# A change to a kernel

A Trainium2 kernel in Tile. Each change is traced through the code before it is run; then its result is given, and at the end why.

## The inputs

From the reference program:

~~~python
D_MODEL = 1024
BATCH = 1
SEQ = 256
DEPTH = 2
GRID_W = 64
CTX_LEN = 256
ATT_HEADS = 8
ATT_KV_HEADS = 2
ATT_HEAD_DIM = 64
ATT_GROUP = ATT_HEADS // ATT_KV_HEADS
WINDOW = 128
ATT_BLOCK = 128
ATT_SPAN = ATT_BLOCK + 2 * WINDOW
ROPE_THETA = 10000.0
ML_HEADS = 4
ML_QK_DIM = 64
ML_V_DIM = 128
ML_CHUNK = 64
ML_CONV = 5
GATE_CAP = 15.0
ATT_WIDTH = ATT_HEADS * ATT_HEAD_DIM
ATT_KV_WIDTH = ATT_KV_HEADS * ATT_HEAD_DIM
ML_QK_WIDTH = ML_HEADS * ML_QK_DIM
ML_WIDTH = ML_HEADS * ML_V_DIM
ML_GATES = 4 * ML_HEADS
MIX_WIDTH = ATT_WIDTH + ML_WIDTH
SPLIT_SIZES = (ATT_WIDTH, ATT_KV_WIDTH, ATT_KV_WIDTH, ML_QK_WIDTH, ML_QK_WIDTH, ML_WIDTH, ML_WIDTH, ML_GATES)
IN_WIDTH = ATT_WIDTH + 2 * ATT_KV_WIDTH + 2 * ML_QK_WIDTH + 2 * ML_WIDTH + ML_GATES
FFN_DIM = 2816
N_EXPERTS = 8
TOP_K = 2
EPS = 1e-6
HEAD_DIM = 64
N_MIX_HEADS = D_MODEL // HEAD_DIM
CONV_WIDTH = D_MODEL // 4
CONV_GROUPS = CONV_WIDTH // HEAD_DIM
RET_HEADS = (N_MIX_HEADS - CONV_GROUPS) // 2
def setup_inputs(seed=0):
    out = dict(first_inputs(seed))
    for name, value in second_inputs(seed + 1).items():
        if name != "x":
            out[name + "_2"] = value
    return out
def setup_inputs(seed=0):
    import zlib
    import numpy as np
    out = dict(_drawn_inputs(seed))
    spreads = {}
    factors = {'norm1_g': 3.488,
     'norm2_g': 3.143,
     'conv_b': 7.092,
     'attn_sink': 8.0,
     'g_att': 5.706,
     'g_ml': 7.583,
     'b_router': 8.0,
     'rel_bias_2': 5.198}
    for name, (base, spread) in spreads.items():
        noise = np.random.default_rng([zlib.crc32(name.encode()), seed]).standard_normal(out[name].shape)
        drawn = base * np.exp(spread * noise) if base else spread * noise
        out[name] = jnp.asarray(drawn.astype(out[name].dtype))
    for name, factor in factors.items():
        out[name] = (out[name] * factor).astype(out[name].dtype)
    return out
~~~

## The kernel

This version passes the check below. Parts that the changes do not touch are left out, as marked.

~~~python
from contextlib import ExitStack, contextmanager
import numpy as np
import concourse.bass as bass
import concourse.tile as tile
from concourse import mybir
from concourse.bass import ds
from concourse._compat import with_exitstack
F32 = mybir.dt.float32
F32R = mybir.dt.float32r
BF = mybir.dt.bfloat16
I32 = mybir.dt.int32
U32 = mybir.dt.uint32
AF = mybir.ActivationFunctionType
ALU = mybir.AluOpType
AX = mybir.AxisListType.X
PSUM = bass.MemoryType.PSUM
D = 1024
KC = 8
S = 256
T = 512
FF = 2816
NFC = FF // 128
NEG = -1.0e30
# ... lines 24 to 29 stand in the diff
            ("ln1_g_2", 16), ("ln1_b_2", 16), ("ln2_g_2", 16), ("ln2_b_2", 16),
            ("conv_w_2", 12), ("ffn_conv_w_2", 132)]
VEC = {}
_o = 0
for _n, _r in VEC_ROWS:
    VEC[_n] = _o
    _o += _r
NV = _o
CBLOB = {}
_o = 0
for _n, _w in [("ident", 128), ("UO", 256), ("OL", 256), ("MF", 256), ("MB", 256), ("rope_p", 128),
# ... lines 41 to 52 left out
def constants():
# ... lines 54 to 68 left out
    P = np.zeros((128, 128), f)
# ... lines 70 to 90 left out
    P = np.zeros((128, 128), f)
# ... lines 92 to 105 left out
    dec = np.zeros((128, 6, S), f)
# ... lines 107 to 115 left out
    buck = np.where(n < 16, n, np.minimum(large, 31))
# ... lines 117 to 145 left out
        for c0 in (768, 2304):
# ... lines 147 to 160 left out
    for k0, n, cols in piece_list(name):
# ... lines 162 to 167 left out
    for k0, n, cols in piece_list(name):
# ... lines 169 to 174 left out
def tile_kernel(ctx, tc, A, out, dbg=None, stop=None, mark=lambda s: None):
    nc = tc.nc
    V, SC, PE, GP = nc.vector, nc.scalar, nc.tensor, nc.gpsimd
# ... lines 178 to 181 left out
    cst = ctx.enter_context(tc.tile_pool(name="cst", bufs=1))
    ring = ctx.enter_context(tc.tile_pool(name="ring", bufs=1))
    ps = ctx.enter_context(tc.tile_pool(name="ps", bufs=1, space=PSUM))
    dram = ctx.enter_context(tc.tile_pool(name="dr", bufs=1, space=bass.MemoryType.DRAM))
    NB = {"A": 2, "S": 3, "T": 2, "P": 1}
    turn = [0]
    def bank(tag="A"):
        return ps.tile([128, 512], F32, name="bk" + tag, tag=tag, bufs=NB[tag])
    def bank2():
        turn[0] += 1
        return bank("ASS"[turn[0] % 3])
    xT = cst.tile([128, KC, T], F32, name="xT")
    vec = cst.tile([128, NV], F32, name="vec")
    cb = cst.tile([128, NCB], F32, name="cb")
    nc.scalar.dma_start(vec, A["vecs"])
    nc.scalar.dma_start(cb[:, :NC1], A["consts"][:, :NC1])
    def C(n, lo=0, hi=None):
        o, w = CBLOB[n]
        return cb[:, o + lo:o + (w if hi is None else hi)]
    def vcol(n, j, k=1):
        return vec[:, VEC[n] + j:VEC[n] + j + k]
# ... lines 203 to 210 stand in the diff
    seq = {"raw": 0, "hl": 0}
    def slot(kind, dt):
        which = 1 if kind == "raw" else 2
        turn = seq[kind] % sum(r[which] for r in rings)
        seq[kind] += 1
        for r in rings:
            if turn < r[which]:
                return r[0].tile([128, 2048 if kind == "raw" else 1024], dt, name=kind, tag=kind, bufs=r[which])
            turn -= r[which]
    def load(name, i, layer=None):
# ... lines 221 to 225 left out
        nc.sync.dma_start(raw[:, :n * w], bass.AP(tensor=src.tensor, offset=src.offset + base,
# ... lines 227 to 231 left out
    def piece(name, i, layer=None):
        raw, n, w = ahead.pop((name, i, layer), None) or load(name, i, layer)
        g = -(-n // -(-n // (1024 // w)))
        H, L = [], []
        for k in range(0, n, g):
            m = min(g, n - k) * w
            hi, lo = slot("hl", F32R), slot("hl", F32R)
            r = raw[:, k * w:k * w + m]
            SC.copy(hi[:, :m], r)
            V.tensor_sub(lo[:, :m], r, hi[:, :m].bitcast(F32))
            for j in range(0, m, w):
                H.append(hi[:, j:j + w])
                L.append(lo[:, j:j + w])
        return H, L
    def mm3(o, wh, wl, xh, xl, start, stop):
        PE.matmul(o, wh, xh, start=start, stop=False)
        PE.matmul(o, wh, xl, start=False, stop=False)
        PE.matmul(o, wl, xh, start=False, stop=stop)
    def mm3t(o, th, tl, wh, wl, start, stop):
        PE.matmul(o, th, wh, start=start, stop=False)
        PE.matmul(o, th, wl, start=False, stop=False)
        PE.matmul(o, tl, wh, start=False, stop=stop)
    def hilo(hi, lo, src, scale=None):
        SC.copy(hi, src)
        V.tensor_sub(lo, src, hi.bitcast(F32))
    cur = {}
    def t2k(name, dt=F32):
        return cur["w"].tile([128, 512], dt, name=name, tag="t2k", bufs=cur["n2"])
    def t1k(name, dt=F32):
        return cur["w"].tile([128, 256], dt, name=name, tag="t1k", bufs=cur["n1"])
    def big(name, shape=(4, T), dt=F32R):
        return cur["b"].tile([128] + list(shape), dt, name=name, tag="big", bufs=cur["nb"])
    @contextmanager
    def phase(name, nb, n2, n1):
        with tc.tile_pool(name=name, bufs=1, reuse_waits="tile") as p:
# ... lines 267 to 278 left out
    V.tensor_add(sel, C("ident", 0, 2)[0:4], C("ident", 2, 4)[0:4])
# ... lines 280 to 315 left out
    def rstd_of(o, p, eps):
        t = rows("sq", o.shape[-1])
        SC.activation(o, p, AF.Abs_reciprocal_sqrt, bias=small[:, eps:eps + 1])
        V.scalar_tensor_tensor(t, p, EPS[eps], o, op0=ALU.add, op1=ALU.mult)
        V.scalar_tensor_tensor(t, t, -0.5, o, op0=ALU.mult, op1=ALU.mult)
        V.scalar_tensor_tensor(o, t, 1.5, o, op0=ALU.add, op1=ALU.mult)
    def rows(name, N):
        return ring.tile([128, 512], F32, name=name, tag=name, bufs=2 if name == "sq" else 1)[:, :N]
# ... lines 324 to 334 left out
    def adaln(N, a=None, b=None, full=None):
        xa, seen, P, acc = [], [], [], []
        def chunk(c):
            if a is not None and not xa:
                xa.extend([full[:, c, :] for c in range(KC)] if full is not None else big8("xa"))
            sq = rows("sq" if seen else "rstd", N)
# ... lines 341 to 357 left out
        def rest():
            r = factor()
            hi, lo = (None, None) if full is not None else act_pair()
            for c in range(KC):
                V.tensor_mul(xa[c][:, :N], xa[c][:, :N], r)
                for s, h in halves(N):
                    if full is not None:
                        SC.activation(xa[c][:, h], xa[c][:, h], AF.Identity, bias=b[:, c, s:s + 1])
                        continue
                    SC.activation(hi[c][:, h], xa[c][:, h], AF.Identity, bias=b[:, c, s:s + 1])
                    V.scalar_tensor_tensor(lo[c][:, h], xa[c][:, h], b[:, c, s:s + 1], hi[c][:, h].bitcast(F32),
                                           op0=ALU.add, op1=ALU.subtract)
            return hi, lo
        return chunk, factor, rest
    def residual(l, c, p, N, j):
        for s in range(N // S):
            V.scalar_tensor_tensor(xT[:, c, s * S:(s + 1) * S], p[:, s * S:(s + 1) * S], mod[l][:, j + c, s:s + 1],
                                   xT[:, c, s * S:(s + 1) * S], op0=ALU.mult, op1=ALU.add)
    def gemm_fm(wh, wl, j, hi, lo, t0, N, p=None, start=True, stop=True, k0=0):
        if p is None:
            p = bank()[:, :N]
        n = len(wh)
        for kc in range(n):
# ... lines 381 to 386 stand in the diff
        if True:
            vtok = mx.tile([128, 4, 128], F32, name="vtok")
            gsm = mx.tile([128, 4, 16], F32, name="gsm")
            bg = mx.tile([128, 16], F32, name="bg")
            GP.dma_start(bg, bass.AP(tensor=A["b_gates"].tensor, offset=A["b_gates"].offset + 16 * l, ap=[[0, 128], [1, 16]]))
            snk = mx.tile([128, 8], F32, name="snk")
            GP.dma_start(snk, bass.AP(tensor=A["attn_sink"].tensor, offset=A["attn_sink"].offset + 8 * l, ap=[[0, 128], [1, 8]]))
            vm = mx.tile([128, 4, 4, 129], F32, name="vm")
            V.memset(vm[:, :, :, 128:129], 1.0)
            cin = [mx.tile([128, 2, 260], F32, name=f"cin{i}") for i in range(2)]
# ... lines 397 to 399 left out
            qk = big("qk", (4, 2, S), F32)
# ... lines 401 to 405 left out
            def tmpm(tag, w=512, bufs=2, dt=F32):
                return mx.tile([128, w], dt, name=tag, tag=tag, bufs=bufs)
            mark(f"mix{l}.w_in")
            def pieces(*ids):
                ws = [piece("w_in", i, l) for i in ids]
                return sum((w[0] for w in ws), []), sum((w[1] for w in ws), [])
            w = pieces(0, 1)
            pv = [bank(t)[:, :328] for t in "SSSP"]
# ... lines 414 to 426 left out
            def gates():
# ... lines 428 to 432 left out
                fl = mx.tile([128, 4, 2, 4], F32, name="fl")
# ... lines 434 to 444 left out
                for st in range(2):
                    c0, c1 = 2 * st, 2 * st + 1
                    p = bank("T")
                    pv = p[:, :16].rearrange("p (t d h) -> p t d h", t=2, d=2)
# ... lines 449 to 570 left out
                    def turned():
                        pt = bank("T")
                        for k in range(nk):
                            PE.transpose(pt[:, k * 128:(k + 1) * 128], hold["P"][:, k * 128:(k + 1) * 128], ident)
                        PT = hold["PT"] = t2k("PT")
                        (SC.copy if g or i % 2 else V.tensor_copy)(PT[:, :NK], pt[:, :NK])
# ... lines 577 to 617 left out
            def rope(dst, src):
                p = bank("T")
                PE.matmul(p[:, :S], C("rope_p"), src, start=True, stop=True)
                t2 = t1k("rp2")
# ... lines 622 to 646 left out
            mark(f"mix{l}.conv")
            w = pieces(4)
            for j in range(2):
                conv_chunk(2 + j, gemm_fm(*w, j, hi, lo, 0, T), (0, 1))
            wh, wl = piece("w_in", 5, l)
            p = gemm_fm(wh, wl, 0, hi, lo, 0, T)
            kf = t2k("kf")
            SC.copy(kf, p)
            rope(kf[:, :S], kf[:, :S])
            for g in range(2):
                b = slice(64 * g, 64 * g + 64)
                o = slice(64 - 64 * g, 128 - 64 * g)
                SC.copy(K1[g][b, :], kf[b, :])
                V.tensor_sub(K2[g][b, :], kf[b, :], K1[g][b, :].bitcast(F32))
                SC.copy(K1[g][o, :], kf[b, :])
                V.tensor_sub(K2[g][o, :], kf[b, :], K1[g][b, :].bitcast(F32))
# ... lines 663 to 689 stand in the diff
            for f in job((6,), [lambda w, j=j: queries(Q[0], j, w) for j in range(2)], 2)[1:]:
                f()
            w = pieces(7)
            for j in range(2):
                conv_chunk(j, gemm_fm(*w, j, hi, lo, 0, NX), (0,) if last else (0, 1))
            gates()
            units = [u for st in sts for u in attend(0, Q[0], st)]
            jv = job((2, 3), [lambda w, t=t: values(t, w) for t in range(4)], 1.4)
            Q[1] = big("qst")
            jq = job((8,), [lambda w, j=j: queries(Q[1], j, w) for j in range(2)], NX // 256)
            mods = [mod_piece(*todo.pop(0)) for _ in range(FE[l])]
            run(units, [jv] + mods[0:3] + [jq] + mods[3:6])
            mods = mods[6:]
            mh, ml = act_pair()
            def finish(st, ml_part):
                tt = slice(2 * st, 2 * st + 2)
# ... lines 706 to 721 left out
                def turn(c):
                    p = bank("T")
                    for t in range(2):
                        src = att if c < 4 else hml
                        PE.transpose(p[:, t * 128:(t + 1) * 128], src[:, 2 * st + t, (c % 4) * 128:(c % 4 + 1) * 128], ident)
                    if c < 4:
                        z, g = p[:, :S], vcol("g_att", 4 * l + c)
                    else:
                        z, g = t1k("zz"), gh[:, 4 * l + c - 4:4 * l + c - 3]
                        V.scalar_tensor_tensor(z, om[:, c - 4, cols], 1.0, p[:, :S], op0=ALU.add, op1=ALU.mult)
                    SC.activation(mh[c][:, cols], z, AF.Copy, scale=g)
                    V.scalar_tensor_tensor(ml[c][:, cols], z, g, mh[c][:, cols].bitcast(F32), op0=ALU.mult, op1=ALU.subtract)
                c0 = 4 if ml_part else 0
# ... lines 735 to 739 left out
            units, early, late = [], [], []
# ... lines 741 to 780 left out
        chunk, factor, _ = adaln(T)
# ... lines 782 to 790 left out
        hi, lo = act_pair()
# ... lines 792 to 801 left out
        def after(c):
            if not nxt:
                nxt.extend(adaln(T, *mod_scale(0, 2, "norm2_g")))
            nxt[0](c)
# ... lines 806 to 811 left out
        hi, lo = nxt[2]()
        for k0, n in ((0, 8), (8, 8), (16, 6)):
# ... lines 814 to 852 left out
        hi, lo = nxt[2]()
        nxt = []
        def after(c):
            if not nxt:
                nxt.extend(adaln(S, *mod_scale(1, 2, "norm2_g"), xT[:, :, S:]))
            nxt[0](c)
# ... lines 859 to 864 left out
    with phase("moe", 0, 3, 0) as mp:
# ... lines 866 to 878 left out
        GP.dma_start(br, bass.AP(tensor=A["b_router"].tensor, offset=A["b_router"].offset, ap=[[0, 128], [1, 8]]))
# ... lines 880 to 893 left out
            w2 = rp.tile([128, 2], F32, name="w2", bufs=2)
# ... lines 895 to 967 left out
        for e in range(8):
# ... lines 969 to 974 left out
            ws = mp.tile([128, 1], F32, name="ws", bufs=2)
# ... lines 976 to 982 left out
            for i in range(11):
                p = bank()
                for k in range(2):
                    wh, wl = piece("exp_w13", 2 * i + k, e)
# ... lines 987 to 993 left out
                pt = bank("T")
# ... lines 995 to 1003 left out
            for i in range(11):
                if i == IGA and j == 1 and e < 7:
                    nx = gather(e + 1)
                wh, wl = piece("exp_w2", i, e)
# ... lines 1008 to 1012 left out
            yh = mp.tile([128, D], F32R, name="yh")
            yl = mp.tile([128, D], F32R, name="yl")
            for q in range(2):
                sl = slice(q * 512, (q + 1) * 512)
                SC.activation(yh[:, sl], yb[q], AF.Copy, scale=ws)
                V.scalar_tensor_tensor(yl[:, sl], yb[q], ws, yh[:, sl].bitcast(F32), op0=ALU.mult, op1=ALU.subtract)
            back = (e, yh, yl, OT)
        scatter(*back)
        mark("moe.end")
        rings.pop()
        mpx.close()
        dump("accY", accY)
    dump("x4", xT)
    if stop == "moe":
        return
    mark("b2.pre")
# ... lines 1029 to 1036 stand in the diff
    def pair8():
        hi = b2.tile([128, KC, S], F32R, name="ph", tag="ph", bufs=2)
        lo = b2.tile([128, KC, S], F32R, name="pl", tag="pl", bufs=2)
        return [hi[:, c, :] for c in range(KC)], [lo[:, c, :] for c in range(KC)]
    X = [xT[:, c, :S] for c in range(KC)]
    hi, lo = pair8()
    r = nxt[1]()
    for c in range(KC):
        SC.activation(X[c], X[c], AF.Copy, scale=vcol("final_g", c))
    for c in range(KC):
        V.tensor_mul(X[c], X[c], r)
        hilo(hi[c], lo[c], X[c])
    dump("xsb", xT)
    def position_bias():
# ... lines 1051 to 1274 stand in the diff
                for q in range(3):
                    wh, wl = piece("w_down_2", 3 * c + q, l)
                    n = len(wh)
                    for j in range(2):
# ... lines 1279 to 1299 stand in the diff
    e1 = ds(ev, 1)
    def tile_of(tag, shape, bufs=1):
        return mp.tile([128] + list(shape), F32, name="o" + tag, tag=tag, bufs=bufs)
    col = tile_of("ocol", (2, 3))
    for t in range(2):
        V.tensor_copy(col[:, t, 0:1], rank[:, t, e1])
        V.tensor_copy(col[:, t, 1:2], sel8[:, t, e1])
        V.tensor_copy(col[:, t, 2:3], cmb[:, t, e1])
        V.tensor_scalar(col[:, t, 0:1], col[:, t, 0:1], -128.0, None, op0=ALU.add)
    O = tile_of("O", (2, 128))
    for t in range(2):
        V.tensor_scalar(O[:, t, :], C("iota"), col[:, t, 0:1], col[:, t, 1:2], op0=ALU.is_equal, op1=ALU.mult)
    ws = tile_of("ws", (1,), 2)
# ... lines 1313 to 1339 left out
    for i in range(11):
        pp = bank()
# ... lines 1342 to 1348 left out
        pt = bank("T")
# ... lines 1350 to 1403 left out
~~~

## The check

Each version is built for the chip and then run in the instruction-level simulator with its race detector on. The run must end, and the outputs must be finite and agree with the reference within bounds. A version can fail by a data race, a semaphore race, a deadlock, NaN or inf, wrong values, a read of memory that it has not written, or a refusal by the build. The simulator fills memory that was never written with NaN and refuses most reads of bytes that still belong to an earlier tile. Tile gives a tile its slot at its first write; tiles of one tag take their slots in the order in which the code first writes them, while other ready work may be reordered; a deadlock over slots is found when the kernel is built.

## Change 1, to the kernel above

~~~diff
--- before.py
+++ after.py
@@ -24,6 +24,7 @@
 ALPHA = (2.0 * 2) ** 0.25
 EPS = (1e-6, 1e-5)
 NPRE, R2, ISC, IGA = 6, (3, 3), 2, 3
+NT1 = 8
 FB, FC, FD, FE = 2, 2, (0, 1, 1, 1, 1, 1, 1, 1, 1, 1, 1), (12, 10)
 VEC_ROWS = [("c", 8), ("c_ctx", 8), ("norm1_g", 16), ("norm2_g", 16), ("final_g", 8), ("b_mod", 96),
             ("conv_w", 40), ("conv_b", 8), ("g_att", 8), ("g_ml", 8),
@@ -203,8 +204,8 @@
     ident = C("ident")
     ones = C("UO", 128)
     small = cst.tile([128, 8], F32, name="small")
-    for i, e in enumerate(EPS):
-        V.memset(small[:, i:i + 1], e)
+    for i, e in enumerate(EPS + (4 * EPS[1],)):
+        V.memset(small[:, (0, 1, 3)[i]:(0, 1, 3)[i] + 1], e)
     V.memset(small[:, 2:3], 1.0)
     eps6, eps5, one1 = small[:, 0:1], small[:, 1:2], small[:, 2:3]
     rings = [(ring, 3, 8)]
@@ -381,6 +382,29 @@
             mm3(p, wh[kc][:, j * 128:(j + 1) * 128], wl[kc][:, j * 128:(j + 1) * 128],
                 hi[k0 + kc][:, t0:t0 + N], lo[k0 + kc][:, t0:t0 + N], start and kc == 0, stop and kc == n - 1)
         return p
+    def runner():
+        flight = []
+        def run(units, jobs):
+            flat = []
+            for i, jb in enumerate(jobs):
+                if i == 0:
+                    flat.append((0, jb[1]))
+                for k, f in enumerate(jb[2:]):
+                    flat.append((jb[0], f))
+                    if k == 0 and i + 1 < len(jobs):
+                        flat.append((0, jobs[i + 1][1]))
+            total = sum(c for c, _ in flat)
+            done = 0
+            for k, u in enumerate(units):
+                flight.append(u)
+                for d in range(min(3, len(flight))):
+                    if flight[-1 - d][d]:
+                        flight[-1 - d][d]()
+                while flat and (flat[0][0] == 0 or done * len(units) < (k + 1) * total):
+                    c, f = flat.pop(0)
+                    done += c
+                    f()
+        return run
     def token_mixing(l, last, hi, lo, after):
         NX = S if last else T
         mx = cur["b"]
@@ -663,27 +687,7 @@
             def job(ids, fs, cost):
                 w = []
                 return [cost, lambda: w.extend(pieces(*ids))] + [lambda f=f: f(w) for f in fs]
-            flight = []
-            def run(units, jobs):
-                flat = []
-                for i, jb in enumerate(jobs):
-                    if i == 0:
-                        flat.append((0, jb[1]))
-                    for k, f in enumerate(jb[2:]):
-                        flat.append((jb[0], f))
-                        if k == 0 and i + 1 < len(jobs):
-                            flat.append((0, jobs[i + 1][1]))
-                total = sum(c for c, _ in flat)
-                done = 0
-                for k, u in enumerate(units):
-                    flight.append(u)
-                    for d in range(min(3, len(flight))):
-                        if flight[-1 - d][d]:
-                            flight[-1 - d][d]()
-                    while flat and (flat[0][0] == 0 or done * len(units) < (k + 1) * total):
-                        c, f = flat.pop(0)
-                        done += c
-                        f()
+            run = runner()
             mark(f"mix{l}.att0")
             sts = (0,) if last else (1, 0)
             Q = [big("qst"), None]
@@ -1029,8 +1033,8 @@
     b2 = ctx.enter_context(tc.tile_pool(name="b2", bufs=1))
     cb2 = b2.tile([128, NCB2], F32, name="cb2")
     GP.dma_start(cb2, A["consts2"])
-    bias = b2.tile([128, 6, S], F32, name="bias")
-    cur.update(b=b2, w=b2, nb=4, n2=4, n1=6)
+    bias = b2.tile([128, 6, 384], F32, name="bias")
+    cur.update(b=b2, w=b2, nb=4, n2=6, n1=NT1)
     def C2(n):
         o, w = CBLOB2[n]
         return cb2[:, o:o + w]
@@ -1051,224 +1055,346 @@
         rbt = b2.tile([33, 6], F32, name="rbt")
         V.memset(rbt, NEG)
         GP.dma_start(rbt[0:32, :], A["rel_bias_2"])
-        p = bank("T")
-        PE.matmul(p[0:6, :384], rbt, C2("buck")[0:33, :], start=True, stop=True)
-        u = b2.tile([6, 384], F32, name="u")
-        V.tensor_copy(u, p[0:6, :384])
-        ud = dram.tile([6, 384], F32, name="ud")
-        nc.sync.dma_start(ud, u)
-        for h in range(6):
-            hk = t2k("hk")
-            nc.sync.dma_start(hk[:, :256], bass.AP(tensor=ud.tensor, offset=ud.offset + 384 * h, ap=[[1, 128], [1, 256]]))
+        hk = b2.tile([128, 6, 256], F32, name="hk")
+        def rows_of():
             p = bank("T")
-            PE.matmul(p[:, :256], C2("anti"), hk[:, :256], start=True, stop=True)
-            V.tensor_copy(bias[:, h, :], p[:, :256])
-    def layernorm(l, which):
+            PE.matmul(p[0:6, :384], rbt, C2("buck")[0:33, :], start=True, stop=True)
+            u = b2.tile([6, 384], F32, name="u")
+            V.tensor_copy(u, p[0:6, :384])
+            ud = dram.tile([6, 384], F32, name="ud")
+            nc.sync.dma_start(ud, u)
+            nc.sync.dma_start(hk, bass.AP(tensor=ud.tensor, offset=ud.offset, ap=[[1, 128], [384, 6], [1, 256]]))
+        def spread(h):
+            p = bank("T")
+            PE.matmul(p[:, :256], C2("anti"), hk[:, h, :], start=True, stop=True)
+            V.tensor_copy(bias[:, h, 128:384], p[:, :256])
+            SC.copy(bias[:, h, 0:128], p[:, 128:256])
+        return rows_of, spread
+    def layernorm(l, which, final=False):
         g, b = f"ln{which}_g_2", f"ln{which}_b_2"
-        hi, lo = pair8()
-        p = bank("T")
-        for c in range(KC):
-            PE.matmul(p[:, :S], ones, X[c], start=c == 0, stop=c == KC - 1)
-        mu = t1k("mu")
-        SC.activation(mu, p[:, :S], AF.Copy, scale=1.0 / D)
-        p = bank("T")
-        for c in range(KC):
-            V.tensor_sub(X[c], X[c], mu)
-            sq = t1k("sq")
+        sh = b2.tile([128, S], F32, name="lnsh")
+        s12 = b2.tile([128, 2 * S], F32, name="lns")
+        s1, s2 = s12[:, :S], s12[:, S:]
+        pp = []
+        def squares(c):
+            sq = t1k("sq") if c else s2
             SC.activation(sq, X[c], AF.Square, scale=1.0 / 32.0)
-            PE.matmul(p[:, :S], ones, sq, start=c == 0, stop=c == KC - 1)
-        r = t1k("rstd")
-        rstd_of(r, p[:, :S], 1)
-        for c in range(KC):
-            V.tensor_mul(X[c], X[c], r)
-            V.tensor_scalar(X[c], X[c], vcol(g, 8 * l + c), vcol(b, 8 * l + c), op0=ALU.mult, op1=ALU.add)
-            hilo(hi[c], lo[c], X[c])
-        return hi, lo
-    def chunks(i, l, hi, lo):
-        wh, wl = piece("w_in_2", i, l)
-        p = bank2()
-        out = []
-        for j in range(wh[0].shape[1] // 128):
-            out.append(gemm_fm(wh, wl, j, hi, lo, 0, S, p[:, j * S:(j + 1) * S]))
-        return out
-    def mixer(l, hi, lo):
-        with tc.tile_pool(name=f"hm{l}", bufs=1) as mx:
-            def tok3(i):
-                t3 = mx.tile([128, 2, 384], F32, name=f"tok{i}")
-                P2 = [bank2()[:, :384] for _ in range(2)]
-                k0 = 0
-                for q in range(2):
-                    wh, wl = piece("w_in_2", i + q, l)
-                    n = len(wh)
-                    for t in range(2):
-                        for kc in range(n):
-                            mm3t(P2[t], hi[k0 + kc][:, t * 128:(t + 1) * 128], lo[k0 + kc][:, t * 128:(t + 1) * 128],
-                                 wh[kc], wl[kc], q == 0 and kc == 0, q == 1 and kc == n - 1)
-                    k0 += n
-                for t in range(2):
+            return sq
+        def add_up(c):
+            sq = squares(c)
+            if c == 1:
+                V.tensor_add(s1, X[0], X[1])
+            if c > 1:
+                V.tensor_add(s1, s1, X[c])
+            if c:
+                V.tensor_add(s2, s2, sq)
+        def chunk(c, p):
+            if c == 2:
+                ps_ = bank("T")
+                PE.matmul(ps_[:, :S], ones, s1, start=True, stop=True)
+                SC.activation(sh, ps_[:, :S], AF.Copy, scale=1.0 / 256.0)
+                for k in range(KC):
+                    if k < 2:
+                        V.tensor_sub(X[k], X[k], sh)
+                    else:
+                        V.scalar_tensor_tensor(X[k], X[k], ALPHA, sh, op0=ALU.mult, op1=ALU.subtract)
+                    if k == 3:
+                        V.tensor_add(X[c], X[c], p)
+                for k in range(3):
+                    add_up(k)
+                return
+            if c < 2:
+                V.scalar_tensor_tensor(X[c], X[c], ALPHA, p, op0=ALU.mult, op1=ALU.add)
+                if c == 1:
+                    V.tensor_add(s1, X[0], X[1])
+                return
+            V.tensor_add(X[c], X[c], p)
+            if c < KC - 2:
+                return add_up(c)
+            if c == KC - 2:
+                pp.append(bank("T"))
+                PE.matmul(pp[0], ones, s12, start=True, stop=False)
+            sq = squares(c)
+            PE.matmul(pp[0][:, :S], ones, X[c], start=False, stop=False)
+            PE.matmul(pp[0][:, S:2 * S], ones, sq, start=False, stop=c == KC - 1)
+        def rest():
+            hi, lo = (None, None) if final else pair8()
+            mu, r = t1k("mu"), t1k("rstd")
+            m2, v = t1k("m2"), t1k("var")
+            SC.activation(m2, pp[0][:, :S], AF.Square, scale=1.0 / D)
+            SC.activation(mu, pp[0][:, :S], AF.Copy, scale=1.0 / D)
+            V.tensor_sub(v, pp[0][:, S:2 * S], m2)
+            V.tensor_sub(X[0], X[0], mu)
+            rstd_of(r, v, 1)
+            for c in range(KC):
+                if c:
+                    V.tensor_sub(X[c], X[c], mu)
+                V.tensor_mul(X[c], X[c], r)
+                gc, bc = vcol(g, 8 * l + c), vcol(b, 8 * l + c)
+                if not final:
+                    SC.activation(hi[c], X[c], AF.Identity, scale=gc, bias=bc)
+                if final and c % 2:
+                    V.tensor_scalar(X[c], X[c], gc, bc, op0=ALU.mult, op1=ALU.add)
+                    nc.sync.dma_start(out[:, c - 1:c + 1, :], xT[:, c - 1:c + 1, :S])
+                else:
+                    SC.activation(X[c], X[c], AF.Identity, scale=gc, bias=bc)
+                if not final:
+                    V.tensor_sub(lo[c], X[c], hi[c].bitcast(F32))
+            return hi, lo
+        return chunk, rest
+    def mixer(l, hi, lo, after):
+        with tc.tile_pool(name=f"hm{l}", bufs=1, reuse_waits="tile") as mx:
+            def pieces(*ids):
+                ws = [piece("w_in_2", i, l) for i in ids]
+                return sum((w[0] for w in ws), []), sum((w[1] for w in ws), [])
+            def tok(P2, t3, w, k, t):
+                for kc in k:
+                    mm3t(P2[t], hi[kc][:, t * 128:(t + 1) * 128], lo[kc][:, t * 128:(t + 1) * 128],
+                         w[0][kc], w[1][kc], kc == 0, kc == KC - 1)
+                if kc == KC - 1:
                     SC.copy(t3[:, t, :], P2[t])
-                return t3
-            rv = tok3(0)
+            def tile3(name, shape=(3, S)):
+                return mx.tile([128] + list(shape), F32, name=name)
+            rv, mv = tile3("rv", (2, 384)), tile3("mv", (2, 384))
+            qr, kr, qm, km, rg = [tile3(n) for n in ("qr", "kr", "qm", "km", "rg")]
+            yt, ym = tile3("yt", (2, 384)), tile3("ym", (2, 384))
+            cc, cx, cy = tile3("cc", (2, S)), tile3("cx", (2, S + 2)), tile3("cy", (2, S))
+            V.memset(cx[:, :, 0:2], 0.0)
             mh, ml = pair8()
-            qr = mx.tile([128, 3, S], F32, name="qr")
-            kr = mx.tile([128, 3, S], F32, name="kr")
-            for i in range(3):
-                for j, p in enumerate(chunks(4 + i, l, hi, lo)):
-                    dst, j = ((qr, 0), (qr, 1), (qr, 2), (kr, 0), (kr, 1), (kr, 2))[2 * i + j]
+            pend = []
+            def flush():
+                while pend:
+                    pend.pop(0)()
+            def gemm(f):
+                P = []
+                def step(w, j):
+                    if j == 0:
+                        P.append(bank())
+                    p = gemm_fm(*w, j, hi, lo, 0, S, P[0][:, j * S:(j + 1) * S])
+                    flush()
+                    f(j, p)
+                return step
+            def job(i, f, n=2):
+                w = []
+                st = gemm(f)
+                return [1, lambda: w.extend(pieces(i))] + [lambda j=j: st(w, j) for j in range(n)]
+            def rotated(dst):
+                def f(j, p):
+                    t, k = dst[j]
                     s = t1k("rs")
                     SC.copy(s, p)
-                    pr = bank("T")
-                    PE.matmul(pr[:, :S], C2("rot_p"), s, start=True, stop=True)
-                    t2 = t1k("r2")
-                    V.tensor_mul(t2, pr[:, :S], C2("rot_s"))
-                    V.tensor_mul(s, s, C2("rot_c"))
-                    V.tensor_add(dst[:, j, :], s, t2)
-            mark(f"b2.{l}.ret")
+                    def turn():
+                        pr = bank("T")
+                        PE.matmul(pr[:, :S], C2("rot_p"), s, start=True, stop=True)
+                        t2 = t1k("r2")
+                        V.tensor_mul(t2, pr[:, :S], C2("rot_s"))
+                        V.tensor_mul(s, s, C2("rot_c"))
+                        V.tensor_add(t[:, k, :], s, t2)
+                    pend.append(turn)
+                return f
+            def plain(dst):
+                def f(j, p):
+                    t, k = dst[j]
+                    SC.activation(t[:, k, :], p, AF.Copy, scale=0.125 if t is qm else 1.0)
+                return f
+            def silu2(k0):
+                def f(j, p):
+                    SC.activation(rg[:, k0 + j, :], p, AF.Tanh, scale=0.5)
+                    V.scalar_tensor_tensor(rg[:, k0 + j, :], rg[:, k0 + j, :], 1.0, p, op0=ALU.add, op1=ALU.mult)
+                return f
+            def conv_c(j, p):
+                SC.copy(cc[:, j, :], p)
+            def conv_h(j, p):
+                V.tensor_mul(cx[:, j, 2:], cc[:, j, :], p)
+                w = lambda k: vcol("conv_w_2", 6 * l + 2 * k + j)
+                SC.activation(cy[:, j, :], cx[:, j, 0:S], AF.Copy, scale=w(0))
+                for k in (1, 2):
+                    V.scalar_tensor_tensor(cy[:, j, :], cx[:, j, k:k + S], w(k), cy[:, j, :], op0=ALU.mult, op1=ALU.add)
+            def conv_b(j, p):
+                V.tensor_mul(cy[:, j, :], cy[:, j, :], p)
+                hilo(mh[6 + j], ml[6 + j], cy[:, j, :])
             dec = C2("decay").rearrange("p (h t) -> p h t", h=6)
-            yt = mx.tile([128, 2, 384], F32, name="yt")
-            W = []
-            po = [bank("S"), bank("S")]
-            for h in range(6):
+            po = [None]
+            def pair_bank(h):
+                if h % 2 == 0:
+                    po[0] = bank("P")
+                return po[0], po[0][:, :256].rearrange("p (t h e) -> p t h e", t=2, h=2)[:, :, h % 2, :]
+            def pv(o, W, v, h):
+                e = slice(64 * h, 64 * h + 64)
+                PE.matmul(o[:, 0, :], W[:, 0:128], v[:, 0, e], start=True, stop=True)
+                PE.matmul(o[:, 1, :], W[:, 128:256], v[:, 0, e], start=True, stop=False)
+                PE.matmul(o[:, 1, :], W[:, 256:384], v[:, 1, e], start=False, stop=True)
+            def retention(h):
                 c, b = h // 2, slice(64 * (h % 2), 64 * (h % 2) + 64)
-                sp = bank("T")
-                PE.matmul(sp[:, :256], kr[b, c, 0:128], qr[b, c, :], start=True, stop=True)
-                PE.matmul(sp[:, 256:384], kr[b, c, 128:256], qr[b, c, 128:256], start=True, stop=True)
-                W = t2k("W")
-                V.tensor_mul(W[:, :256], sp[:, :256], dec[:, h, :])
-                V.tensor_mul(W[:, 256:384], sp[:, 256:384], dec[:, h, 0:128])
-                o = slice(64 * h, 64 * h + 64)
-                PE.matmul(po[0][:, o], W[:, 0:128], rv[:, 0, o], start=True, stop=True)
-                PE.matmul(po[1][:, o], W[:, 128:256], rv[:, 0, o], start=True, stop=False)
-                PE.matmul(po[1][:, o], W[:, 256:384], rv[:, 1, o], start=False, stop=True)
-            for t in range(2):
-                y = t2k("ry")[:, :384].rearrange("p (h e) -> p h e", h=6)
-                pv = po[t][:, :384].rearrange("p (h e) -> p h e", h=6)
-                st = mx.tile([128, 2, 6], F32, name="st", bufs=2)
-                V.tensor_reduce(st[:, 0, :], pv, axis=AX, op=ALU.add)
-                V.tensor_scalar(st[:, 0, :], st[:, 0, :], 1.0 / 64.0, None, op0=ALU.mult)
-                V.tensor_sub(y, pv, st[:, 0, :][:, :, None].to_broadcast([128, 6, 64]))
-                sq = t2k("rsq")[:, :384]
-                SC.activation(sq, y.rearrange("p h e -> p (h e)"), AF.Square, scale=0.125)
-                V.tensor_reduce(st[:, 1, :], sq.rearrange("p (h e) -> p h e", h=6), axis=AX, op=ALU.add)
-                SC.activation(st[:, 1, :], st[:, 1, :], AF.Sqrt, bias=eps5)
-                V.reciprocal(st[:, 1, :], st[:, 1, :])
-                V.tensor_mul(yt[:, t, :].rearrange("p (h e) -> p h e", h=6), y,
-                             st[:, 1, :][:, :, None].to_broadcast([128, 6, 64]))
-            if l == 0:
-                position_bias()
-            mark(f"b2.{l}.w_in2")
-            mv = tok3(2)
-            qm = mx.tile([128, 3, S], F32, name="qm")
-            km = mx.tile([128, 3, S], F32, name="km")
-            for i in range(3):
-                for j, p in enumerate(chunks(7 + i, l, hi, lo)):
-                    dst, j, sc = ((qm, 0, 0.125), (qm, 1, 0.125), (qm, 2, 0.125), (km, 0, 1.0), (km, 1, 1.0),
-                                  (km, 2, 1.0))[2 * i + j]
-                    SC.activation(dst[:, j, :], p, AF.Copy, scale=sc)
-            mark(f"b2.{l}.moba")
-            ym = mx.tile([128, 2, 384], F32, name="ym")
-            po = [bank("S"), bank("S")]
-            den = mx.tile([128, 2, 6], F32, name="dn")
-            for h in range(6):
+                W = []
+                def scores():
+                    sp = bank("S")
+                    PE.matmul(sp[:, :256], kr[b, c, 0:128], qr[b, c, :], start=True, stop=True)
+                    PE.matmul(sp[:, 256:384], kr[b, c, 128:256], qr[b, c, 128:256], start=True, stop=True)
+                    W.append(t2k("W"))
+                    V.tensor_mul(W[0][:, :256], sp[:, :256], dec[:, h, :])
+                    V.tensor_mul(W[0][:, 256:384], sp[:, 256:384], dec[:, h, 0:128])
+                def sums():
+                    p, o = pair_bank(h)
+                    pv(o, W[0], rv, h)
+                    if h % 2 == 0:
+                        return
+                    y = t1k("ry").rearrange("p (g e) -> p g e", g=4)
+                    pg = p[:, :256].rearrange("p (g e) -> p g e", g=4)
+                    st = mx.tile([128, 2, 4], F32, name="st", bufs=2)
+                    V.tensor_reduce(st[:, 0, :], pg, axis=AX, op=ALU.add)
+                    V.tensor_scalar(st[:, 0, :], st[:, 0, :], 1.0 / 64.0, None, op0=ALU.mult)
+                    V.tensor_sub(y, pg, st[:, 0, :][:, :, None].to_broadcast([128, 4, 64]))
+                    sq = t1k("rsq")
+                    SC.activation(sq, y.rearrange("p g e -> p (g e)"), AF.Square, scale=0.125)
+                    V.tensor_reduce(st[:, 1, :], sq.rearrange("p (g e) -> p g e", g=4), axis=AX, op=ALU.add)
+                    SC.activation(st[:, 1, :], st[:, 1, :], AF.Sqrt, bias=small[:, 3:4], scale=4.0)
+                    V.reciprocal(st[:, 1, :], st[:, 1, :])
+                    V.tensor_mul(yt[:, :, 128 * c:128 * c + 128].rearrange("p t (h e) -> p t h e", h=2),
+                                 y.rearrange("p (t h) e -> p t h e", t=2),
+                                 st[:, 1, :].rearrange("p (t h) -> p t h", t=2)[:, :, :, None].to_broadcast([128, 2, 2, 64]))
+                return scores, None, sums
+            def moba(h):
                 c, b = h // 2, slice(64 * (h % 2), 64 * (h % 2) + 64)
-                sp = bank("T")
-                PE.matmul(sp[:, 128:256], qm[b, c, 0:128], km[b, c, 0:128], start=True, stop=True)
-                PE.matmul(sp[:, 256:512], qm[b, c, 128:256], km[b, c, :], start=True, stop=True)
-                z = t2k("z")
-                V.tensor_add(z[:, 128:256], sp[:, 128:256], bias[:, h, 128:256])
-                V.tensor_add(z[:, 256:512], sp[:, 256:512], bias[:, h, :])
-                m = mx.tile([128, 2], F32, name="mm", bufs=4)
-                o = slice(64 * h, 64 * h + 64)
-                for t, (c0, c1) in enumerate(((128, 256), (256, 512))):
-                    V.tensor_reduce(m[:, t:t + 1], z[:, c0:c1], axis=AX, op=ALU.max)
-                V.tensor_scalar(m, m, -1.0, None, op0=ALU.mult)
-                P = t2k("P")
-                for t, (c0, c1) in enumerate(((128, 256), (256, 512))):
-                    SC.activation(P[:, c0:c1], z[:, c0:c1], AF.Exp, bias=m[:, t:t + 1], accum_out=den[:, t, h:h + 1])
-                pt = bank("T")
-                for k in range(1, 4):
-                    PE.transpose(pt[:, k * 128:(k + 1) * 128], P[:, k * 128:(k + 1) * 128], ident)
-                PT = t2k("PT")
-                SC.copy(PT[:, 128:512], pt[:, 128:512])
-                PE.matmul(po[0][:, o], PT[:, 128:256], mv[:, 0, o], start=True, stop=True)
-                PE.matmul(po[1][:, o], PT[:, 256:384], mv[:, 0, o], start=True, stop=False)
-                PE.matmul(po[1][:, o], PT[:, 384:512], mv[:, 1, o], start=False, stop=True)
-            V.reciprocal(den, den)
-            for t in range(2):
-                V.tensor_mul(ym[:, t, :].rearrange("p (h e) -> p h e", h=6),
-                             po[t][:, :384].rearrange("p (h e) -> p h e", h=6),
-                             den[:, t, :][:, :, None].to_broadcast([128, 6, 64]))
-            mark(f"b2.{l}.w_in3")
-            rg = mx.tile([128, 3, S], F32, name="rg")
-            for i in range(2):
-                for j, p in enumerate(chunks(10 + i, l, hi, lo)):
-                    SC.activation(rg[:, 2 * i + j, :], p, AF.Silu)
-            for c in range(3):
+                hold = {}
+                def scores():
+                    sp = bank("S")
+                    PE.matmul(sp[:, 0:128], qm[b, c, 0:128], km[b, c, 0:128], start=True, stop=True)
+                    PE.matmul(sp[:, 128:384], qm[b, c, 128:256], km[b, c, :], start=True, stop=True)
+                    z = t2k("z")
+                    V.tensor_add(z[:, :384], sp[:, :384], bias[:, h, :])
+                    m = mx.tile([128, 2], F32, name="mm", bufs=4)
+                    for t, (c0, c1) in enumerate(((0, 128), (128, 384))):
+                        V.tensor_reduce(m[:, t:t + 1], z[:, c0:c1], axis=AX, op=ALU.max)
+                    V.tensor_scalar(m, m, -1.0, None, op0=ALU.mult)
+                    P = hold["P"] = t2k("P")
+                    if h % 2 == 0:
+                        den[0] = mx.tile([128, 2, 2], F32, name="dn", bufs=3)
+                    hold["den"] = den[0]
+                    for t, (c0, c1) in enumerate(((0, 128), (128, 384))):
+                        SC.activation(P[:, c0:c1], z[:, c0:c1], AF.Exp, bias=m[:, t:t + 1],
+                                      accum_out=den[0][:, t, h % 2:h % 2 + 1])
+                def turned():
+                    pt = bank("T")
+                    for k in range(3):
+                        PE.transpose(pt[:, k * 128:(k + 1) * 128], hold["P"][:, k * 128:(k + 1) * 128], ident)
+                    PT = hold["PT"] = t2k("PT")
+                    SC.copy(PT[:, :384], pt[:, :384])
+                def sums():
+                    p, o = pair_bank(h)
+                    pv(o, hold["PT"], mv, h)
+                    if h % 2 == 0:
+                        return
+                    dn = hold["den"]
+                    V.reciprocal(dn, dn)
+                    V.tensor_mul(ym[:, :, 128 * c:128 * c + 128].rearrange("p t (h e) -> p t h e", h=2),
+                                 p[:, :256].rearrange("p (t h e) -> p t h e", t=2, h=2),
+                                 dn[:, :, :, None].to_broadcast([128, 2, 2, 64]))
+                return scores, turned, sums
+            den = [None]
+            def turn(y, c):
                 p = bank("T")
                 for t in range(2):
-                    PE.transpose(p[:, t * 128:(t + 1) * 128], yt[:, t, c * 128:(c + 1) * 128], ident)
-                V.tensor_mul(rg[:, c, :], rg[:, c, :], p[:, :S])
-                hilo(mh[c], ml[c], rg[:, c, :])
-            for c in range(3):
-                p = bank("T")
+                    PE.transpose(p[:, t * 128:(t + 1) * 128], y[:, t, c * 128:(c + 1) * 128], ident)
+                if y is yt:
+                    V.tensor_mul(rg[:, c, :], rg[:, c, :], p[:, :S])
+                    hilo(mh[c], ml[c], rg[:, c, :])
+                else:
+                    hilo(mh[3 + c], ml[3 + c], p[:, :S])
+            run = runner()
+            w = pieces(0, 1)
+            P2 = [bank2()[:, :384] for _ in range(2)]
+            for kc in range(KC):
                 for t in range(2):
-                    PE.transpose(p[:, t * 128:(t + 1) * 128], ym[:, t, c * 128:(c + 1) * 128], ident)
-                hilo(mh[3 + c], ml[3 + c], p[:, :S])
-            cc = mx.tile([128, 2, S], F32, name="cc")
-            cx = mx.tile([128, 2, S + 2], F32, name="cx")
-            V.memset(cx[:, :, 0:2], 0.0)
-            cbh = mx.tile([128, 2, S], F32, name="cbh")
-            pc = chunks(12, l, hi, lo)
-            for j in range(2):
-                SC.copy(cc[:, j, :], pc[j])
-            pc = chunks(13, l, hi, lo)
-            for j in range(2):
-                V.tensor_mul(cx[:, j, 2:], cc[:, j, :], pc[j])
-            pc = chunks(14, l, hi, lo)
-            for j in range(2):
-                y = t1k("cy")
-                w = lambda k: vcol("conv_w_2", 6 * l + 2 * k + j)
-                V.tensor_scalar(y, cx[:, j, 0:S], w(0), None, op0=ALU.mult)
-                for k in (1, 2):
-                    V.scalar_tensor_tensor(y, cx[:, j, k:k + S], w(k), y, op0=ALU.mult, op1=ALU.add)
-                V.tensor_mul(y, y, pc[j])
-                hilo(mh[6 + j], ml[6 + j], y)
-        mark(f"b2.{l}.w_out")
-        for i in range(4):
-            wh, wl = piece("w_out_2", i, l)
-            for j in range(2):
-                c = 2 * i + j
-                p = gemm_fm(wh, wl, j, mh, ml, 0, S, bank2()[:, :S])
-                V.scalar_tensor_tensor(X[c], X[c], ALPHA, p, op0=ALU.mult, op1=ALU.add)
-    def conv_ffn(l, hi, lo):
-        with tc.tile_pool(name=f"cf{l}", bufs=1) as fp:
+                    tok(P2, rv, w, (kc,), t)
+            if l == 0:
+                pb[0]()
+            qk = [rotated(((qr, 0), (qr, 1))), rotated(((qr, 2), (kr, 0))), rotated(((kr, 1), (kr, 2)))]
+            for i in range(2):
+                for f in job(4 + i, qk[i])[1:]:
+                    f()
+            w2 = []
+            PV = []
+            def tok_step(k, t):
+                if not PV:
+                    PV.extend(bank()[:, :384] for _ in range(2))
+                tok(PV, mv, w2, k, t)
+                flush()
+            jt = [1.5, lambda: w2.extend(pieces(2, 3))] + [lambda t=t: tok_step(range(KC), t) for t in range(2)]
+            jm = [job(7 + i, plain((((qm, 0), (qm, 1)), ((qm, 2), (km, 0)), ((km, 1), (km, 2)))[i])) for i in range(3)]
+            mark(f"b2.{l}.ret")
+            none = (None,) * 3
+            units = [none] + [retention(h) for h in range(6)]
+            if l == 0:
+                units += [(None, None, lambda h=h: (pb[1](h), pb[1](h + 1))) for h in (0, 2, 4)]
+            run(units, [job(6, qk[2]), jt] + jm)
+            mark(f"b2.{l}.moba")
+            T = lambda y, c: (None, None, lambda: turn(y, c))
+            M = [moba(h) for h in range(6)]
+            units = M[:3] + [T(yt, 0)] + M[3:4] + [T(yt, 1)] + M[4:5] + [T(ym, 0), T(yt, 2), T(ym, 1)] + M[5:] + [none] * 2
+            run(units, [job(10, silu2(0)), job(11, silu2(2), 1), job(12, conv_c), job(13, conv_h), job(14, conv_b)])
+            mark(f"b2.{l}.w_out")
+            for i in (0, 2):
+                w = [piece("w_out_2", i + j, l) for j in range(2)]
+                P4 = [bank2()[:, :S] for _ in range(4)]
+                for k0, k1 in ((0, 3), (6, 8), (3, 6)):
+                    for c in range(4):
+                        wh, wl = w[c // 2]
+                        gemm_fm(wh[k0:k1], wl[k0:k1], c % 2, mh, ml, 0, S, P4[c], k0 == 0, k0 == 3, k0)
+                    if i == 0 and k0 == 0:
+                        turn(ym, 2)
+                for c in range(4):
+                    after(2 * i + c, P4[c])
+    def conv_ffn(l, hi, lo, after):
+        with tc.tile_pool(name=f"cf{l}", bufs=1, reuse_waits="tile") as fp:
             ca = [fp.tile([128, 2, S + 2], F32, name=f"ca{i}") for i in range(2)]
             for t in ca:
                 V.memset(t[:, :, 0:2], 0.0)
             F = []
+            fh8, fl8 = pair8()
             for i in range(11):
-                wh, wl = piece("w_up_2", 2 * i, l)
-                p = bank()
-                for j in range(2):
-                    gemm_fm(wh, wl, j, hi, lo, 0, S, p[:, j * S:(j + 1) * S])
+                w = [piece("w_up_2", 2 * i, l)]
+                if i == 0:
+                    w.append(piece("w_up_2", 1, l))
+                    P = [bank2()[:, :S] for _ in range(4)]
+                    for kc in range(KC):
+                        for m in range(4):
+                            wh, wl = w[m // 2]
+                            gemm_fm(wh[kc:kc + 1], wl[kc:kc + 1], m % 2, hi, lo, 0, S, P[m], kc == 0, kc == KC - 1, kc)
+                else:
+                    p = bank()
+                    P = [p[:, :S], p[:, S:]]
+                    for j in range(2):
+                        gemm_fm(*w[0], j, hi, lo, 0, S, P[j])
                 a = ca[i % 2]
-                SC.copy(a[:, :, 2:], p.rearrange("p (j t) -> p j t", j=2))
+                if i:
+                    SC.copy(a[:, :, 2:], p.rearrange("p (j t) -> p j t", j=2))
+                for j in range(0 if i else 2):
+                    SC.copy(a[:, j, 2:], P[j])
                 y = t2k("fy")
                 for j in range(2):
-                    w = lambda k: vcol("ffn_conv_w_2", 66 * l + 22 * k + 2 * i + j)
+                    w_ = lambda k: vcol("ffn_conv_w_2", 66 * l + 22 * k + 2 * i + j)
                     yj = y[:, j * S:(j + 1) * S]
-                    V.tensor_scalar(yj, a[:, j, 0:S], w(0), None, op0=ALU.mult)
+                    V.tensor_scalar(yj, a[:, j, 0:S], w_(0), None, op0=ALU.mult)
                     for k in (1, 2):
-                        V.scalar_tensor_tensor(yj, a[:, j, k:k + S], w(k), yj, op0=ALU.mult, op1=ALU.add)
+                        V.scalar_tensor_tensor(yj, a[:, j, k:k + S], w_(k), yj, op0=ALU.mult, op1=ALU.add)
                 SC.activation(y, y, AF.Gelu)
-                wh, wl = piece("w_up_2", 2 * i + 1, l)
-                p = bank()
-                for j in range(2):
-                    gemm_fm(wh, wl, j, hi, lo, 0, S, p[:, j * S:(j + 1) * S])
-                V.tensor_mul(y, y, p)
-                fh = fp.tile([128, 2, S], F32R, name="fh", bufs=11)
-                fl = fp.tile([128, 2, S], F32R, name="fl", bufs=11)
-                hilo(fh.rearrange("p j t -> p (j t)"), fl.rearrange("p j t -> p (j t)"), y)
+                if i:
+                    w.append(piece("w_up_2", 2 * i + 1, l))
+                    p = bank()
+                    for j in range(2):
+                        gemm_fm(*w[1], j, hi, lo, 0, S, p[:, j * S:(j + 1) * S])
+                    V.tensor_mul(y, y, p)
+                for j in range(0 if i else 2):
+                    V.tensor_mul(y[:, j * S:(j + 1) * S], y[:, j * S:(j + 1) * S], P[2 + j])
+                if i < 4:
+                    fh, fl = fh8[2 * i:2 * i + 2], fl8[2 * i:2 * i + 2]
+                    for j in range(2):
+                        hilo(fh[j], fl[j], y[:, j * S:(j + 1) * S])
+                else:
+                    fh, fl = [fp.tile([128, 2, S], F32R, name=n, bufs=7) for n in ("fh", "fl")]
+                    hilo(fh.rearrange("p j t -> p (j t)"), fl.rearrange("p j t -> p (j t)"), y)
+                    fh, fl = [[t[:, j, :] for j in range(2)] for t in (fh, fl)]
                 F.append((fh, fl))
             for c in range(4):
                 P2 = [bank2()[:, :S] for _ in range(2)]
@@ -1279,21 +1405,23 @@
                         for kc in range(n):
                             k = 8 * q + kc
                             mm3(P2[j], wh[kc][:, j * 128:(j + 1) * 128], wl[kc][:, j * 128:(j + 1) * 128],
-                                F[k // 2][0][:, k % 2, :], F[k // 2][1][:, k % 2, :], k == 0, k == NFC - 1)
+                                F[k // 2][0][k % 2], F[k // 2][1][k % 2], k == 0, k == NFC - 1)
                 for j in range(2):
-                    V.scalar_tensor_tensor(X[2 * c + j], X[2 * c + j], ALPHA, P2[j], op0=ALU.mult, op1=ALU.add)
+                    after(2 * c + j, P2[j])
+    pb = position_bias()
     for l in range(2):
         mark(f"b2.{l}.w_in")
-        mixer(l, hi, lo)
+        n1 = layernorm(l, 1)
+        mixer(l, hi, lo, n1[0])
         mark(f"b2.{l}.ln1")
-        hi, lo = layernorm(l, 1)
+        hi, lo = n1[1]()
         dump(f"ln1{l}", xT)
         mark(f"b2.{l}.ffn")
-        conv_ffn(l, hi, lo)
+        n2 = layernorm(l, 2, l == 1)
+        conv_ffn(l, hi, lo, n2[0])
         mark(f"b2.{l}.ln2")
-        hi, lo = layernorm(l, 2)
+        hi, lo = n2[1]()
         dump(f"ln2{l}", xT)
-    nc.sync.dma_start(out, xT[:, :, :S])
 def overflow(tc, mp, bank, A, ev, rank, sel8, cmb, htk, accY, C, ident):
     nc = tc.nc
     V, SC, PE = nc.vector, nc.scalar, nc.tensor
~~~

### Trace

1. The hunks, in order.
 - `NT1 = 8` is a new constant.
 - `small` gains column 3 = 4·1e-5.
 - `runner()` is hoisted out of `token_mixing`, which now calls `run = runner()`.
 - `bias` becomes `[128, 6, 384]`; `t2k` goes from 4 to 6 buffers and `t1k` from 6 to 8.
 - `position_bias` splits into `rows_of` and `spread`, with one `hk` tile.
 - `layernorm` becomes `chunk`/`rest`, with `lnsh`, `lns` and a T bank `pp`.
 - `mixer` is rewritten as units and jobs over A, S, T and P banks.
 - `conv_ffn` keeps its first four F pairs in a `pair8`; `fh`/`fl` drop from 11 to 7 buffers.
 - The output is stored in four DMAs.

2. Hoisted runner. Does the flight state change? `flight = []` is created per `runner()` call, and the call in `token_mixing` sits where the old list was made. Same behaviour. `eps6, eps5, one1` still read columns 0, 1 and 2 of the 8-column `small`. Readers of column 3 in left-out lines cannot be seen.

3. Bias layout. Old t=0 scores used `bias[:, h, 128:256]`, and t=1 used all 256 columns. New columns 0:128 come from `p[:, 128:256]`, and 128:384 from `p[:, :256]`; `z[:, :384]` adds them in that order. The `hk` DMA reads offset p + 384h + j, at most 127+255 = 382 within a 384 row, so it stays in bounds.

4. Is bias written before moba reads it? For l=0 the first run has ten units: none, r0..r5, then spreads at 7, 8, 9, each in stage 2. Spread(0,1) is emitted at step 9. Step 10 emits moba0.scores (bias 0), then spread(2,3); step 11 emits moba1 (bias 1), then spread(4,5); step 12 emits moba2 (bias 2). Every read follows its write in code order.

5. Rotated queries and keys. `pend.append(turn)` delays the write of `t[:, k, :]`. After jobs 4 and 5, kr0 is still pending. Step 0 of the first run has no unit work and runs job 6 j=0, whose `flush()` writes kr0. The total is 2+3+6 = 11. With 10 units 1·10 < 11, and with 7 units 1·7 < 11, so j=1 also runs at step 0 and writes kr1. `tok_step` at step 1 flushes kr2. r0 reads kr0 at step 1, r2 reads kr1 at step 3, r4 reads kr2 at step 5. No unwritten read.

6. Second run: 13 units, total job cost 9. Step 0 runs job 10 j=0 (rg0); step 1, 13 < 18, runs j=1 (rg1); step 2, 26 < 27, runs job 11 (rg2). `T(yt,0)` is unit 3, so its stage 2 comes at step 5. `T(yt,2)`, unit 8, comes at step 10, long after r5's sums (step 1 at the latest). `T(ym,0)` runs at step 9 against M1's sums at step 3; `T(ym,1)` at step 11 against M3's sums at step 6. M5's sums land at step 12, and `turn(ym, 2)` follows in w_out, before the (3,6) pass reads `mh[5]`. By k=12 the loop has run until done = 9, so `mh[6..7]` are written before the (6,8) pass.

7. Could weight slots deadlock? A 256-wide piece of 8 K-chunks takes two hi/lo groups, 4 `hl` slots of 8. After job 6 j=0, `pieces(2, 3)` wants 10 more while job 6 holds 4. Four of its copies wait for job 6 j=1, and the last two for the second `tok_step`, both traced later. Job 6 j=1 needs only its own weights and its already written A bank; nothing in it waits on a later `hl` tile. The scheduler can issue it first, and likewise the second `tok_step`'s matmuls on the first chunks, so there is no cycle.

8. PSUM. `P4` is four consecutive `bank2()` turns of "ASS": at most 3 S or 2 A, matching NB. Each accumulates in its own bank, starting at `k0 == 0` and stopping at `k0 == 3`. ffn's four interleaved groups likewise have separate banks. In P, `pv` starts o1 and adds to it in the next matmul; later starts clear bits only of completed groups. T holds `pp` plus one more, within 2.

9. `pp`: `PE.matmul(pp[0], ones, s12, start=True, stop=False)` sets bits on all 512 columns; later matmuls add with `start=False`. The left half never receives `stop=True`. Is that a fault? The Trainium skill's PSUM page says `last_mm` behaves as 0x0 with no observable effect, and that a synchronised read of a partial sum is allowed. Tile orders the reads. Not a numerical fault.

10. Layernorm arithmetic. c=0,1: X = αX+p. At c=2, `s1` = X0+X1 gives sh, the mean of 256 values; every chunk is shifted by sh and 2..7 are scaled by α; X2 gets p. Chunks 0..5 sum into s12, with s2 first written by `squares(0)`; 6 and 7 enter through the PE. The shift is invisible to the norm. var = E[x²]−mean², since (x/32)² is x²/1024. Correct.

11. Factor of two: `rg` is x(1+tanh(x/2)) = 2·silu. `Sqrt` of 4·var+4ε doubles the deviation, so yt is halved. The product matches. `eps5` times four is the new column.

12. `pair8` lifetimes, two buffers: input (slot 0), mh (slot 1), ln1 (0), fh8 (1), ln2 (0). Each reuse follows the last reader. `lns` and `lnsh` have one buffer and four uses one after another. `t2k` in moba: z, P, PT across three units; each new one waits only for an earlier exp, transpose or pv. `rest` holds four `t1k` of 8.

13. Engine legality: each V instruction takes one PSUM input; `[128,2,2,64]` views are three free dims; `hilo(..., p[:, :S])` reads PSUM on SC and V. `T` is shadowed inside `mixer`, where nothing needs 512. The store `out[:, c-1:c+1, :]` follows activation c−1 and the V write of c.

14. Space. Fixed growth: 3072 (bias) + 6144 (hk) + 4096 + 2048 + 1024 + 2048 = 18432. The scoped peak falls from ffn's 45056+4128 = 49184 to the mixer's about 34112. Net growth is about 3.4 KB. The total depends on constants in left-out lines and cannot be formed.

15. Weighing: emission orders, slots, banks and arithmetic all close. The riskiest access is the left half of `pp`, closed numerically by the full-bank `start=True` matmul and the tracked reads in `rest`. What remains open is a space refusal or a check on the missing stop. The forecast is a pass.

Verdict before the run: it passes the check (chance of passing: 77 in 100).

### Result

The version passed the check.

## Why change 1 passed

A near version read memory that it had not written, or went out of bounds:

~~~text
RuntimeError: Attempt to read data for sbuf tensor kr_16051 (id: 2856) accessed memory that's potentially conflicting with
  - raw_15905 (line 219, id: 2827)
~~~

From that version to this one (the hunks that bear on the fault; 5 others are left out):

~~~diff
--- before.py
+++ after.py
@@ -1323,5 +1324,6 @@
             jm = [job(7 + i, plain((((qm, 0), (qm, 1)), ((qm, 2), (km, 0)), ((km, 1), (km, 2)))[i])) for i in range(3)]
             mark(f"b2.{l}.ret")
-            units = [retention(h) for h in range(6)]
+            none = (None,) * 3
+            units = [none] + [retention(h) for h in range(6)]
             if l == 0:
                 units += [(None, None, lambda h=h: (pb[1](h), pb[1](h + 1))) for h in (0, 2, 4)]
~~~

The easiest place to break was the first read of `kr`. `rotated` does not write `kr`. It queues the write with `pend.append(turn)`, and the next `flush()` performs it.

Before the first run only jobs 4 and 5 have executed, so `kr` chunk 0 is still pending and nothing has written `kr`. `run` emits a step's unit work before that step's jobs. With `units = [none] + [retention(h) for h in range(6)]`, step 0 has no unit work. Job 6 j=0 then flushes chunk 0, and j=1 flushes chunk 1. `retention(0)` scores reach `kr[b, c, 0:128]` at step 1. The next flush, in `tok_step`, writes chunk 2 later in step 1, and `retention(4)` reads it at step 5.

The near version had `units = [retention(h) for h in range(6)]`. Its step 0 ran `retention(0)` scores before the flush that writes `kr` chunk 0, so the matmul read `kr` unwritten. The message fits: the read of `kr_16051` touched memory potentially conflicting with the earlier tile `raw_15905`. It does not name the reading instruction, but in the printed code only the retention scores matmuls read `kr`, and those of `retention(0)` come first. The deciding rule, that most reads may not touch bytes still belonging to an earlier tile, comes from the check. The emission order comes from the code.

On a chip. No chip run of this version is shown, and a pass in the simulator leaves that open.

The trace in hindsight. The forecast was right. Step 5 decided it: kr0 pending after jobs 4 and 5, written at step 0, read at step 1. Its counts recompute: total 2+3+6 = 11, and 10 < 11 and 7 < 11 let j=1 run at step 0. Step 15 named the left half of `pp` as the riskiest access, while the near run broke at `kr`, which step 5 had already closed. The pass settles, for this checker, the missing stop on the left half of `pp` and the space sum that step 14 left open. Step 7 rests on piece shapes in left-out lines, and step 2 could not see left-out readers of `small`.

To carry over. When writes are queued and flushed by a later job, and a runner emits unit work before jobs, check at step 0 which queued writes are still pending when the first unit reads.
